# A change to a kernel

A Trainium2 kernel in raw Bass. Each change is traced through the code before it is run; then its result is given, and at the end why.

## The inputs

From the reference program:

~~~python
D_MODEL = 1024
BATCH = 1
SEQ = 512
DEPTH = 2
CTX_LEN = 256
GRID_W = 64
D_MIX = D_MODEL
D_CONV = D_MIX // 2
CONV_WIDTH = 31
H_MLSTM = 4
D_MLSTM = D_MIX - D_CONV
HD_MLSTM = D_MLSTM // H_MLSTM
MLSTM_CHUNK = 64
N_GATES = 4
EVEN_IN = 2 * D_CONV + 4 * D_MLSTM + N_GATES * H_MLSTM
D_POOL = D_MIX // 4
POOL_WINDOWS = (2, 4, 8, 16)
POOL_GROUP = D_POOL // len(POOL_WINDOWS)
HEAD_DIM = 128
N_Q_HEADS = (D_MIX - D_POOL) // HEAD_DIM
N_KV_HEADS = 2
Q_PER_KV = N_Q_HEADS // N_KV_HEADS
D_Q = N_Q_HEADS * HEAD_DIM
D_KV = N_KV_HEADS * HEAD_DIM
ODD_IN = D_POOL + D_Q + 2 * D_KV
Q_BLOCK = 128
ROPE_THETA = 10000.0
D_FF = 256 * ((8 * D_MODEL // 3 + 255) // 256)
FFN_CONV_WIDTH = 3
N_EVEN = (DEPTH + 1) // 2
N_ODD = DEPTH // 2
EPS = 1e-6
ADA_STD = 0.5
kernel_name = 'hybrid_conv_mlstm_pool_gqa_dit_block'
~~~

The reference program's inputs, by name, type and shape:

~~~text
x: float32 [1, 512, 1024]
c: float32 [1, 1024]
ctx: float32 [1, 256, 1024]
c_ctx: float32 [1024]
ada_w: float32 [2, 1024, 6144]
ada_b: float32 [2, 6144]
mix_pre_g: float32 [2, 1024]
mix_post_g: float32 [2, 1024]
ffn_pre_g: float32 [2, 1024]
ffn_post_g: float32 [2, 1024]
ffn_w_in: float32 [2, 1024, 5632]
ffn_conv_w: float32 [2, 3, 2816]
ffn_w_out: float32 [2, 2816, 1024]
even_w_in: float32 [1, 1024, 3088]
even_w_out: float32 [1, 1024, 1024]
conv_dw_w: float32 [1, 31, 512]
conv_ln_g: float32 [1, 512]
conv_ln_b: float32 [1, 512]
mlstm_gate_b: float32 [1, 4, 4]
mlstm_norm_g: float32 [1, 512]
odd_w_in: float32 [1, 1024, 1536]
odd_w_out: float32 [1, 1024, 1024]
pool_w: float32 [1, 4, 64, 64]
pool_scale: float32 [1, 256]
q_norm_g: float32 [1, 128]
k_norm_g: float32 [1, 128]
~~~

## The kernel

This version passes the check below. Parts that the changes do not touch are left out, as marked.

~~~python
from collections import namedtuple
from contextlib import ExitStack
import numpy as np
import concourse.bass as bass
from concourse import mybir
F32 = mybir.dt.float32
F32R = mybir.dt.float32r
ALU = mybir.AluOpType
ACT = mybir.ActivationFunctionType
AX = mybir.AxisListType
P = 128
D = 1024
KD = D // P
LAT = 512
# ... lines 15 to 35 left out
G_LEN = T + 4
class Once:
    def __enter__(self):
        return 0
    def __exit__(self, *_):
        return False
class Steps:
    def __init__(self, eng, sem):
        self.eng, self.sem, self.count, self.reg, self.per, self.first = eng, sem, 0, None, 0, 0
    def done(self, ins):
        self.count += 1
        ins.then_inc(self.sem, 1)
        return self.value()
    def value(self):
        return self.count if self.reg is None else self.reg * self.per + self.count
    def wait(self, value=None):
        self.eng.wait_ge(self.sem, self.value() if value is None else value)
    def loop(self, reg, per):
        self.reg, self.per, self.first = reg, per, self.count
    def end(self, trips):
        assert self.count - self.first == self.per, (self.count - self.first, self.per)
        self.count = self.first + self.per * trips
        self.reg = None
def turns(eng, count):
    return eng.Fori(0, count) if count > 1 else Once()
def plan():
    order = [("cond", 1, 0), ("vec", 1, 0), ("xt", 1, 0), ("ada", 1, 0), ("conv", 4, 2), ("gate", 1, 2), ("qkov", 7, 2),
             ("turned", 2, 0), ("o", 1, 2), ("mlstm", 2, 0), ("out0", 1, KD)]
    for l in range(2):
        if l:
            order += [("in1", 4, 2), ("kin", 1, 2), ("vin", 1, 2), ("att", 2, 0), ("out1", 1, KD)]
        for g, size in enumerate(FFN_GROUPS):
            order += [(f"up{l}{g}", size, 2), (f"down{l}{g}", 1, size)]
    unit, granule, u, n = {}, {}, 0, 0
    for name, units, granules in order:
        unit[name], granule[name] = u, n
        u += units
        n += units * granules
    return unit, granule, n
def token_stages():
    stages, tiles, granules, sums, squares, chain = {}, 0, 0, 0, 0, 0
    for name, nt, ktiles in (("out0", NT, KD), ("down00", NT, 8), ("down01", NT, 8), ("down02", NT, 6),
                             ("out1", NL, KD), ("down10", NL, 8), ("down11", NL, 8), ("down12", NL, 6)):
        edge = name in ("out0", "down02", "out1", "down12")
        stages[name] = TokenStage(nt, ktiles // 2, edge, tiles, granules, sums, squares, chain)
        tiles += 2 * nt - 1
        granules += 2 * (ktiles // 2 - 1)
        sums += 2 * nt if name in ("down02", "down12") else 0
        squares += 2 * nt if edge else 0
        chain += nt if edge else 0
    return stages
EDGES = ("out0", "down02", "out1", "down12")
Chunk = namedtuple("Chunk", "vectors seq per_seq cols per_cols")
FIRST = Chunk((0,), 4, 2, 0, 1), Chunk((1,), 5, 2, 0, 1)
SECOND = Chunk((0,), 12, 0, 3, 0), Chunk((1,), 13, 0, 3, 0)
THIRD = Chunk((0,), 14, 2, 4, 2), Chunk((0,), 15, 2, 5, 2)
FOURTH = Chunk((0,), 20, 0, 10, 0), Chunk((0,), 21, 0, 11, 0)
N_SEQ = 22
EVEN = [Chunk((0, 1), q, 0, 4 + q, 0) for q in range(2)]
TAKEN = {FIRST: 2, SECOND: 8, THIRD: 10, FOURTH: 16}
BESIDE = {"out0": (2, 0, 8), "down00": (10, 0, 10)}
SEGMENTS = (((0, 0, 1, None), (0, 1, 3, FIRST), (1, 0, 1, SECOND), (1, 1, 3, THIRD), (2, 0, 1, FOURTH), (2, 1, 2, None)),
            tuple((g, 0, size // 2, None) for g, size in enumerate(FFN_GROUPS)))
TokenStage = namedtuple("TokenStage", "nt half edge tiles granules sums squares chain")
ORDER = (4, 5, 0, 1, 2, 3)
def mlstm_steps():
    steps, e = [], 0
    for s in ORDER:
        if s < NL:
            of_tile = [(0, s * P, LAT), (1, 0, (s + 1) * P)]
        else:
            of_tile = [(0, 0, LAT), (0, s * P, T), (1, 0, LAT), (1, LAT, (s + 1) * P)]
        steps.append([(e + n, x) for n, x in enumerate(of_tile)])
        e += len(of_tile)
    return steps
STEPS = mlstm_steps()
TOUCHES = [[(q, d, t) for q in range(NT) for _, (d, t0, t1) in STEPS[q] for t in range(t0 // P, t1 // P)
            if (6 * d + t) // 3 == b] for b in range(4)]
FIRST_TOUCH = [x[0] for x in TOUCHES]
LAST_TOUCH = [x[-1] for x in TOUCHES]
ITEMS = [("S", 0, q) for q in range(6)]
ITEMS += [("X", h - 1, 0) if q == "X" else ("S", h, q) for h in range(1, HEADS) for q in (0, 1, 2, "X", 3, 4, 5)]
ITEMS += [("X", HEADS - 1, 0)]
ADA_PARTS = {(0, 4): (0, 1), (0, 5): (2, 3), (2, 1): (0, 1, 2, 3)}
ADA_PARTS |= {(h, q): (q - 2,) for h in (1, 3) for q in range(2, 6)}
def build(nc, a, out):
    U, G, N_GRANULES = plan()
    TOK = token_stages()
    ctx = ExitStack()
    with ctx:
        used = {}
        def sem(name):
            if name not in used:
                used[name] = ctx.enter_context(nc.semaphore(name))
            return used[name]
        base = (nc.sbuf_base + 31) // 32 * 32
        top = nc.sbuf_usable_end
        at = [base]
        def place(name, shape, dt=F32, offset=None):
            size = int(np.prod(shape[1:])) * (2 if dt == mybir.dt.bfloat16 else 4)
            if offset is None:
                offset = at[0]
                at[0] += (size + 31) // 32 * 32
                assert at[0] <= top, (name, at[0] - top)
            assert offset + size <= top, name
            return nc.alloc_sbuf_tensor_at(name, shape, dt, offset=offset)
        x = place("x", [P, NT, D])
        H0 = at[0]
        h_hi = place("h_hi", [P, KD, T], F32R)
        h_lo = place("h_lo", [P, KD, T], F32R)
        RAW = at[0]
        raw = place("raw", [P, 2, 4, 256])
        W_HI = at[0]
        w_hi = place("w_hi", [P, 4, 4, 256], F32R)
        W_LO = at[0]
        w_lo = place("w_lo", [P, 4, 4, 256], F32R)
        ident = place("ident", [P, P])
        ones = place("ones", [P, P])
        vec0 = place("vec0", [P, 92])
        vec1 = place("vec1", [P, 84])
        ffn_cw = place("ffn_cw", [P, 2, 66])
        dw_w = place("dw_w", [P, TAPS, 4])
        mods = place("mods", [P, 2, 6, KD, 2])
        cond = place("cond", [P, KD, 2])
        small = place("small", [P, 72])
        st, yroot, xroot = (small[:, 12 * q:12 * q + 12].rearrange("p (q j) -> p q j", q=2) for q in range(3))
        ysq = small[:, 36:48].rearrange("p (j q) -> p j q", q=2)
        xsq, eps, gate_b, mark = small[:, 48:54], small[:, 54:55], small[:, 55:57], small[:, 57:69]
        ADA = at[0]
        ada_w = place("ada_w", [P, 4, 2, 512])
        ada_acc = place("ada_acc", [P, 512])
        A0 = at[0]
        ARENA = top // 32 * 32 - A0
        assert ARENA >= 83960, ARENA
        qkov = place("qkov", [P, 16, T], offset=A0)
        negM = place("negM", [P, 2, 2, T], offset=A0 + 8 * T * 4)
        sig_b = place("sig_b", [P, 4, T], offset=A0 + 8 * T * 4)
        v_tok = place("v_tok", [P, NT, HEADS, VW], offset=A0 + 49152)
        EP0 = A0 + 49152 + 12384
        probs_012 = place("probs_012", [P, 3, LAT], offset=EP0)
        rows = place("rows", [P, 6, T], offset=A0 + 49152)
        ln_sq = [place(f"ln_sq{t}", [P, T], offset=ADA + 8192 + 3072 * t if t < 2 else A0 + 30720 + 3072 * (t - 2))
                 for t in range(4)]
        U0 = EP0 + 6144
        conv_u = place("conv_u", [P, 5, U_LEN], offset=U0)
        ln_root = place("ln_root", [P, T], offset=ADA + 2048)
        probs_3 = place("probs_3", [P, LAT], offset=U0 + 4 * U_LEN * 4)
        probs = [probs_012[:, 0, :], probs_012[:, 1, :], probs_012[:, 2, :], probs_3[:, :]]
        h_tok = place("h_tok", [P, NT, P], offset=ADA + 5120)
        merged = place("merged", [P, T], offset=ADA + 8192)
        sq_junk = place("sq_junk", [P, NT, P], offset=ADA + 11264)
        gcols = place("gcols", [P, 4, NT, 8], offset=ADA)
        den = place("den", [P, 2, 4, 3], offset=ADA + 1024)
        hss = place("hss", [P, 2, NT], offset=ADA + 1280)
        hid_hi = place("hid_hi", [P, 8, T], F32R, offset=A0)
        hid_lo = place("hid_lo", [P, 8, T], F32R, offset=A0 + 24576)
        y = place("y", [P, NT, D], offset=A0 + 49152)
        SCR = A0 + 73728
        gpad = place("gpad", [P, 2, G_LEN], offset=SCR)
        hid = place("hid", [P, 8, T], offset=A0 + 24576)
        xn = [place(f"xn{b}", [P, D], offset=SCR + 4096 * b) for b in range(2)]
        tb = [place(f"tb{b}", [P, KD, P], offset=A0 + 18432 + 24576 * b) for b in range(2)]
        junk = place("junk", [P, 512], offset=A0 + 22528)
        junk_x = place("junk_x", [P, D], mybir.dt.bfloat16, offset=A0 + 47104)
        junk_0 = place("junk_0", [P, D], offset=H0)
        gates = [place("gates00", [P, 2, D], offset=A0), place("gates01", [P, 2, D], offset=ADA),
                 place("gates10", [P, 1, D], offset=ADA + 1024), place("gates11", [P, 1, D], offset=ADA + 5120)]
        ada_0 = place("ada_0", [P, 6, KD, 2 * P], offset=A0)
# ... lines 204 to 229 left out
        acc = ctx.enter_context(nc.psum_tensor("acc", [P, 2, 2, 2 * 512], F32))
        m_dram = nc.dram_tensor("m_rows", (2, HEADS, T), F32, kind="Internal").ap()
        g_dram = nc.dram_tensor("g_rows", (6, D), F32, kind="Internal").ap()
# ... lines 233 to 241 left out
        adam_full = [sem("adam_full0"), sem("adam_full1")]
# ... lines 243 to 260 left out
        w_even_out = a["even_w_out"][0].rearrange("(k p) n -> p k n", p=P)
# ... lines 262 to 310 left out
        def load_unit(sp, n, w, col, i=0):
            for part in range(2):
                load(sp, n + part, w[:, 4 * part:4 * part + 4, bass.ds(col, 256)], i)
# ... lines 314 to 319 left out
        def load_ada(sp, seq, l, cols, i=0, per=0):
            for part in range(4):
                sp.wait_ge(ada_used, 4 * seq + part + 1 + 4 * per * i)
                sp.dma_start(ada_w[:, part], w_ada[l][:, 2 * part:2 * part + 2, bass.ds(cols * 512, 512)]
                             ).then_inc(ada_full[part], 16)
        @block.sync
        def _(sp):
            sp.dma_start(ident[:, :], a["identity"]).then_inc(sem("ident_in"), 16)
            for s, name in enumerate(("c", "c_ctx")):
                src = a["c"][0] if name == "c" else a["c_ctx"]
                sp.dma_start(vrows[KD * s:KD * (s + 1), 5, :], src.rearrange("(r p) -> r p", p=P)).then_inc(sem("cond_in"), 16)
            for j in range(NT):
                src = a["x"][0, j * P:(j + 1) * P] if j < NL else a["ctx"][0, (j - NL) * P:(j - NL + 1) * P]
                sp.dma_start(x[:, j, :], src).then_inc(x_in[j], 16)
            def load_ada_0(first, end):
                for o in range(first, end):
                    c = o // 2 + 4 * (o % 2)
                    if o >= 6:
                        sp.wait_ge(ada0_sums, o - 5)
                    sp.dma_start(ada_0[:, o % 6], w_ada[0][:, :, c * 256:(c + 1) * 256]).then_inc(ada0_in[o], 16)
            load_ada_0(0, 6)
            n = G["conv"]
            load(sp, n, w_even[:, 0:4, 512:768])
            load_ada_0(6, 7)
            load(sp, n + 1, w_even[:, 4:8, 512:768])
            load_ada_0(7, 8)
            for q in range(4):
                sp.dma_start(gate_b[4 * (q // 2):4 * (q // 2) + 4, 1 - q % 2:2 - q % 2],
                             a["mlstm_gate_b"][0, q].rearrange("(h o) -> h o", o=1)).then_inc(sem("gate_b_in"), 16)
            load_unit(sp, n + 2, w_even, 0)
            load_ada(sp, 0, 0, 4)
            load_unit(sp, n + 4, w_even, 768)
            load_ada(sp, 1, 0, 5)
            load_unit(sp, n + 6, w_even, 256)
            for part in range(2):
                n = G["gate"] + part
                sp.wait_ge(low, n + 3)
                for q, (dst, src) in enumerate(((0, 4), (4, 12), (32, 0), (36, 8))):
                    if q == 3:
                        sp.wait_ge(sem("gate_parts"), 48 * (part + 1))
                    sp.dma_start(raw[:, n % 2, :, dst:dst + 4],
                                 w_even[:, 4 * part:4 * part + 4, GATE_COL + src:GATE_COL + src + 4]
                                 ).then_inc(raw_full[n % 2] if q == 3 else sem("gate_parts"), 16)
            for j in range(7):
                if j == 5:
                    sp.wait_ge(sem("rows_ready"), 1)
                    for d in range(2):
                        sp.dma_start(m_dram[d], rows[4 * d:4 * d + 4, 1 + d, :]).then_inc(sem("m_out"), 16)
                load_unit(sp, G["qkov"] + 2 * j, w_even, 1024 + 256 * j)
            load_unit(sp, G["o"], w_even, 1024 + 256 * 7)
            for k in range(4):
                load_token(sp, "out0", w_even_out, 0, k)
            def load_ada_m(first, end):
                for e in range(first, end):
                    for half in range(2):
                        if e:
                            sp.wait_ge(adam_used, 2 * (e - 1) + half + 1)
                        else:
                            sp.wait_ge(low, G["out0"] + 8)
                        sp.dma_start(ada_m[:, half], w_ada[0][:, 4 * half:4 * half + 4, (12 + e) * 256:(13 + e) * 256]
                                     ).then_inc(adam_full[half], 16)
            sp.wait_ge(sem("m_out"), 32)
            sp.wait_ge(unit_done, U["turned"] + 2)
            for h in range(HEADS):
                if h == 1:
                    sp.wait_ge(sem("ln_var"), 1)
                if h >= 2:
                    sp.wait_ge(sem("p_used"), 16 * (h - 1))
                sp.dma_start(negM[:, h % 2], m_dram[:, h, :].partition_broadcast(P)).then_inc(sem(f"m_in{h % 2}"), 16)
                load_ada_m(h, h + 1)
            def gate_rows(row, l, comp, streams):
                for s in range(streams):
                    sp.dma_start(g_dram[row + s].rearrange("(k p) -> p k", p=P), mods[:, l, comp, :, s],
                                 allow_slow_non_contiguous=True).then_inc(gates_out, 16)
            def gates_everywhere(row, dst, streams):
                for s in range(streams):
                    sp.dma_start(dst[:, s, :], g_dram[row + s].partition_broadcast(P)).then_inc(gates_in, 16)
            def load_beside(name, w, first, order):
                seq, l, cols = BESIDE[name]
                for what, k in order:
                    if what == "k":
                        load_token(sp, name, w, first, k)
                    else:
                        load_ada(sp, seq + k, l, cols + k)
            sp.wait_ge(adam_used, 8)
            load_beside("out0", w_even_out, 0, (("k", 4), ("k", 5)))
            sp.wait_ge(gates_set, 1)
            gate_rows(0, 0, 2, 2)
            load_beside("out0", w_even_out, 0, (("c", 0), ("c", 1), ("k", 6)))
            sp.wait_ge(gates_out, 32)
            gates_everywhere(0, gates[0], 2)
            load_beside("out0", w_even_out, 0, (("k", 7),))
            for l in range(2):
                if l:
                    w = w_odd
                    for j in range(2):
                        load_unit(sp, G["in1"] + 2 * j, w, 256 * j)
                    sp.wait_ge(unit_done, U["in1"])
                    sp.dma_start(rotw[:, 0, :], a["rotate"]).then_inc(sem("rotw_in"), 16)
                    for dst, name in ((rope, "rope"), (icnt, "pool_count")):
                        sp.dma_start(dst[:, :, :], a[name].rearrange("a p t -> p a t")).then_inc(sem("tab_in"), 16)
                    sp.wait_ge(sem("poolw_zero"), 1)
                    for g in range(4):
                        lo = 64 * (g % 2)
                        sp.dma_start(poolw[lo:lo + 64, g // 2, lo:lo + 64], a["pool_w"][0, g]).then_inc(sem("tab_in"), 16)
                    for j in range(2, 4):
                        load_unit(sp, G["in1"] + 2 * j, w, 256 * j)
                    load_unit(sp, G["kin"], w, 1024)
                    load_unit(sp, G["vin"], w, 1280)
                    sp.wait_ge(x_new, 2 * NT)
                    gates_everywhere(4, gates[2], 1)
                    gates_everywhere(5, gates[3], 1)
                    for k in range(KD):
                        load_token(sp, "out1", w_odd_out, 0, k)
                firsts = [sum(FFN_GROUPS[:g]) for g in range(3)]
                def load_up(g, off, j, i=0):
                    load_unit(sp, G[f"up{l}{g}"] + 4 * off + 2 * j, w_ffn_in[l],
                              i * 256 + ((firsts[g] + 2 * off) * P + j * D_FF), i=i)
                def up_and_chunk(g, off, j, chunk, i):
                    load_ada(sp, chunk.seq, 1, chunk.per_cols * i + chunk.cols, i, chunk.per_seq)
                    load_up(g, off + 1, j, i)
                ahead = False
                for g, off, count, chunks in SEGMENTS[l]:
                    first, name, w = firsts[g], f"down{l}{g}", w_ffn_out[l]
                    if chunks:
                        if not ahead:
                            for j in range(2):
                                load_up(g, off, j)
                        if count > 1:
                            with turns(sp, count - 1) as i:
                                for j in range(2):
                                    up_and_chunk(g, off, j, chunks[j], i)
                        last = off + count == FFN_GROUPS[g] // 2
                        i = count - 1
                        for j, c in enumerate(chunks):
                            load_ada(sp, c.seq, 1, c.per_cols * i + c.cols, i, c.per_seq)
                            if last:
                                for k in (2 * j, 2 * j + 1):
                                    load_token(sp, name, w, first, k)
                            else:
                                load_up(g, off + count, j)
                    elif ahead:
                        with turns(sp, count - 1) as i:
                            for j in range(2):
                                load_up(g, off + 1, j, i)
                    else:
                        with turns(sp, count) as i:
                            for j in range(2):
                                load_up(g, off, j, i)
                    ahead = bool(chunks)
                    if off + count < FFN_GROUPS[g] // 2:
                        continue
                    begun = 4 if chunks else 0
                    ahead = False
                    if not l and g == 2:
                        sp.wait_ge(ada_used, 4 + 4 * N_SEQ)
                        sp.wait_ge(gates_set, 2)
                        gate_rows(2, 0, 5, 2)
                        sp.wait_ge(gates_out, 64)
                        gates_everywhere(2, gates[1], 2)
                    if name in BESIDE:
                        load_beside(name, w, first, (("c", 0), ("k", 4), ("k", 5), ("c", 1), ("k", 6), ("k", 7)))
                    else:
                        for k in range(begun, FFN_GROUPS[g]):
                            load_token(sp, name, w, first, k)
                    if not l and g == 2:
                        sp.wait_ge(gates_set, 3)
                        gate_rows(4, 1, 2, 1)
                        gate_rows(5, 1, 5, 1)
                        sp.wait_ge(gates_out, 96)
            for j in range(NL):
                sp.wait_ge(x_new, TOK["down12"].chain + j + 1)
# ... lines 492 to 501 left out
        def beside_columns(pe, name, e):
            pe.wait_ge(ada_used, 4 * (BESIDE[name][0] + e) + 8)
            for q in range(4):
                for x_ in range(2):
                    at_ = 8 * e + 2 * q + x_
                    last = nc.tensor.matmul(bank(1 - U[name] % 2, 1, 0)[:, at_:at_ + 1], sums_of[x_][:, q * P:(q + 1) * P],
                                            ones[:, 0:1], start=True, stop=True)
            last.then_inc(cols_used, 1)
        def product(pe, u, n, rhs, ready, segs=SEGS[T], i=0, ada=None, of=None, halves=(0, 1), amid=None):
            s = u % 2
            psum_free(pe, u, i)
            for part in range(2):
                slot = (n + part) % 4
                pe.wait_ge(low, n + part + 5 + 4 * i)
                for kk in range(4):
                    k = 4 * part + kk
                    ready(k)
                    for m in halves:
                        c = slice(m * P, (m + 1) * P)
                        for q, (w, x_) in enumerate(((w_hi, rhs[0]), (w_hi, rhs[1]), (w_lo, rhs[0]))):
                            for t0, t1 in segs:
                                last = nc.tensor.matmul(acc[:, s, m, t0:t1], w[:, slot, kk, c], x_[:, k, t0:t1],
                                                        start=(k == 0 and q == 0), stop=(k == KD - 1 and q == 2))
                if amid and not part:
# ... lines 526 to 529 left out
        def first_products(pe, u, n, rhs, segs, ready, between):
            for e, (t0, t1) in enumerate(segs):
                for x in range(2):
# ... lines 533 to 535 left out
                    for part in range(2):
                        m_ = n + 2 * x + part
                        if not e:
                            pe.wait_ge(low, m_ + 5)
                        if not x and not part:
                            ready(e)
                        for kk in range(4):
                            k = 4 * part + kk
                            for m in range(2):
                                c = slice(m * P, (m + 1) * P)
                                for q, (w, x_) in enumerate(((w_hi, rhs[0]), (w_hi, rhs[1]), (w_lo, rhs[0]))):
                                    last = nc.tensor.matmul(acc[:, s, m, t0:t1], w[:, m_ % 4, kk, c], x_[:, k, t0:t1],
# ... lines 548 to 560 left out
        def token_products(pe, name, lhs, ready):
            t, d, n = TOK[name], U[name], G[name]
            nt, half = t.nt, t.half
            def step(a, g, j):
                m_ = n + a * half + g
                for kk in range(2):
                    k = 2 * g + kk
                    for q, (w, x_) in enumerate(((w_hi, lhs[0]), (w_lo, lhs[0]), (w_hi, lhs[1]))):
                        last = nc.tensor.matmul(tile_bank(name, a, j), x_[:, k, j * P:(j + 1) * P],
# ... lines 570 to 612 left out
        def _(pe):
# ... lines 614 to 621 left out
            pe.wait_ge(sem("vec_in"), 16 * N_VECTORS)
            pe.wait_ge(sem("ones_set"), 1)
            psum_free(pe, U["vec"])
            for b, (n, m, col) in enumerate(((92, 0, 0), (84, 0, 128), (66, 0, 256), (66, 0, 384), (124, 1, 0))):
                last = transpose(acc[:, U["vec"] % 2, m, col:col + n], vrows[0:n, b, :], n)
            last.then_inc(unit_done, 1)
            u, v = U["xt"], U["ada"]
            psum_free(pe, u)
            psum_free(pe, v)
            def ada_0_sums(o):
                pe.wait_ge(ada0_in[o], 16)
                c = 512 * (o // 2 % 2) + 256 * (o % 2)
                for k in range(KD):
                    last = nc.tensor.matmul(acc[0:2, v % 2, o // 4, c:c + 256], cond[:, k, :], ada_0[:, o % 6, k, :],
                                            start=(k == 0), stop=(k == KD - 1))
                last.then_inc(ada0_sums, 1)
            def ada_0_cols(p):
                pe.wait_ge(ada0_rows, p + 1)
                for c in range(4):
                    at_ = 512 * (p % 2) + 2 * c
                    last = transpose(acc[:, v % 2, p // 2, at_:at_ + 2], ada_r[0:2, c * P:(c + 1) * P], 2)
                last.then_inc(ada0_cols if p < 3 else unit_done, 1)
            for j in range(NT):
                if j >= 2:
                    pe.wait_ge(xt_taken, j - 1)
                pe.wait_ge(xn_ready, j + 1)
                for k in range(KD):
                    c = 512 * (j % 2) + (k % 4) * P
                    last = transpose(acc[:, u % 2, k // 4, c:c + P], xn[j % 2][:, k * P:(k + 1) * P])
                last.then_inc(xt_full if j < NT - 1 else unit_done, 1)
                ada_0_sums(j)
                if j in (2, 4):
                    ada_0_cols(j // 2 - 1)
            ada_0_sums(6)
            ada_0_cols(2)
            ada_0_sums(7)
            ada_0_cols(3)
            h = (h_hi, h_lo)
            for j in range(4):
                product(pe, U["conv"] + j, G["conv"] + 2 * j, h, always if j else lambda k: pe.wait_ge(h0_ready, k + 1),
                        ada=EVEN[j - 1] if j in (1, 2) else None, of=sums_even[j - 1] if j in (1, 2) else None)
            product(pe, U["gate"], G["gate"], h, always, halves=(0,))
            for j in range(7):
                product(pe, U["qkov"] + j, G["qkov"] + 2 * j, h, always)
            u = U["turned"]
            psum_free(pe, u)
            pe.wait_ge(sem("rows_ready"), 1)
            for x_, row in enumerate((5, 0, 3, 4)):
                for j in range(NT):
                    c = (x_ * NT + j) * 8
                    last = transpose(acc[:, u % 2, 0, c:c + 8], rows[0:8, row, j * P:(j + 1) * P], 8)
            for j in range(NT):
                if j == 3:
                    last.then_inc(unit_done, 1)
                    u += 1
                    psum_free(pe, u)
                for hd in range(HEADS):
                    last = transpose(v_bank(j)[:, hd * P:(hd + 1) * P], qkov[:, 8 + hd, j * P:(j + 1) * P])
            last.then_inc(unit_done, 1)
            def spread_sums(src, slot, ready):
                for t in range(4):
                    ready(t)
                    for (t0, t1), c in zip(SEGS[T], (HALF, U_CTX)):
                        last = nc.tensor.matmul(acc[:, 1, slot, t0:t1], ones[:, :], src(t, t0, t1, c),
                                                start=(t == 0), stop=(t == 3))
                return last
            def conv_mean():
                psum_free(pe, U["mlstm"])
                pe.wait_ge(sem("conv_done"), 1)
                spread_sums(lambda t, t0, t1, c: conv_u[:, t, c:c + t1 - t0], 0, always).then_inc(sem("ln_mean"), 1)
            product(pe, U["o"], G["o"], h, always, amid=conv_mean)
            u = U["mlstm"]
            pe.wait_ge(sem("v_ones"), 1)
            def weigh(hd, q):
                for e, (d, t0, t1) in STEPS[q]:
                    pe.wait_ge(sem("p_ready"), 16 * hd + e + 1)
                    for t in range(t0 // P, t1 // P):
                        b, c = divmod(6 * d + t, 3)
                        dst = acc[:, 0, b // 2, (b % 2) * 512 + c * VW:(b % 2) * 512 + (c + 1) * VW]
                        last = nc.tensor.matmul(dst, probs[e % 4][:, t * P - t0:t * P - t0 + P], v_tok[:, ORDER[q], hd, :],
                                                start=(q, d, t) == FIRST_TOUCH[b], stop=(q, d, t) == LAST_TOUCH[b],
                                                skip_group_check=True)
                    last.then_inc(sem("p_used"), 1)
            def ada_part(hd, q):
                x_, half = divmod(q, 2)
                c = 944 + 4 * hd + 2 * x_
                if not x_:
                    pe.wait_ge(adam_full[half], 16 * (hd + 1))
                for kk in range(4):
                    last = nc.tensor.matmul(acc[:, 0, 1, c:c + 2], ada_m[:, half, kk, x_ * P:(x_ + 1) * P], cond[:, 4 * half + kk, :],
                                            start=False, stop=(half == 1 and kk == 3), skip_group_check=True)
                if x_:
                    last.then_inc(adam_used, 1)
            pending = None
            for z, (kind, hd, q) in enumerate(ITEMS):
                if (kind == "X" or z == 1) and pending:
                    weigh(*pending)
                    pending = None
                if z >= 2:
                    was, of, q_ = ITEMS[z - 2]
                    if was == "S":
                        pe.wait_ge(sem("p_ready"), 16 * of + STEPS[q_][-1][0] + 1)
                    else:
                        pe.wait_ge(sem("merged_ready"), of + 1)
                elif not z:
                    pe.wait_ge(sem("conv_centred"), 4)
                else:
                    pe.wait_ge(sem("ln_rooted"), 1)
                if kind == "S":
                    for t0, t1 in (SEGS[T] if ORDER[q] >= NL else SEGS[LAT]):
                        last = nc.tensor.matmul(acc[:, 1, z % 2, t0:t1], qkov[:, 4 + hd, ORDER[q] * P:(ORDER[q] + 1) * P],
                                                qkov[:, hd, t0:t1], start=True, stop=True)
                else:
                    pe.wait_ge(sem("hn_ready"), hd + 1)
                    for j in range(NT):
                        last = transpose(acc[:, 1, z % 2, j * P:(j + 1) * P], h_tok[:, j, :])
                if z < len(ITEMS) - 1:
                    last.then_inc(sem("slot_full"), 1)
                else:
                    last.then_inc(unit_done, 2)
                if pending:
                    if pending[1] == 0 and hd:
                        pe.wait_ge(sem("sums_read"), hd)
                    weigh(*pending)
                pending = (hd, q) if kind == "S" else None
                if not z:
                    spread_sums(lambda t, t0, t1, c: ln_sq[t][:, t0:t1], 1, lambda t: pe.wait_ge(sem("ln_sq_ready"), t + 1)
                                ).then_inc(sem("ln_var"), 1)
                    psum_free(pe, U["mlstm"] + 1)
                if kind == "S":
                    for part in ADA_PARTS.get((hd, q), ()):
                        ada_part(hd, part)
            def tile_wait(name, e):
                pe.wait_ge(h_tile, TOK[name].chain + 2 * e + 2)
            def ffn(l, edge, tokens):
                segs, nt = SEGS[tokens], tokens // P
                for g, off, count, chunks in SEGMENTS[l]:
                    if not off:
                        if g:
                            pe.wait_ge(tile_free, TOK[f"down{l}{g - 1}"].tiles + nt + 2)
                        else:
                            first_products(pe, U[f"up{l}0"], G[f"up{l}0"], h, [(256 * e, 256 * e + 256) for e in range(nt // 2)],
                                           lambda e: tile_wait(edge, e), lambda e: None if e else turn(pe, edge, nt - 1))
                            off, count = off + 1, count - 1
                    u, n = U[f"up{l}{g}"] + 2 * off, G[f"up{l}{g}"] + 4 * off
                    if count:
                        with turns(pe, count) as i:
                            for j in range(2):
                                product(pe, u + j, n + 2 * j, h, always, segs=segs, i=i, ada=chunks[j] if chunks else None, of=sums_of[j:])
                    if off + count == FFN_GROUPS[g] // 2:
                        hid0 = sum(FFN_GROUPS[:g]) // 2 + FT // 2 * l
                        token_products(pe, f"down{l}{g}", (hid_hi, hid_lo),
                                       lambda k: pe.wait_ge(sem("hid_ready"), hid0 + k // 2 + 1))
            token_products(pe, "out0", h, lambda k: pe.wait_ge(sem("conv_low") if k < 4 else h_ready, k % 4 + 1))
            ffn(0, "out0", T)
            first_products(pe, U["in1"], G["in1"], h, [(0, 256), (256, 512)], lambda e: tile_wait("down02", e),
                           lambda e: turn(pe, "down02", NT - 2 + e) if e < 2 else None)
            own, other = U["in1"] % 2, 1 - U["in1"] % 2
            def head_sums(first_tile, end_tile, to):
                for m in range(first_tile, end_tile):
                    pe.wait_ge(sem("asq_ready"), m + 1)
                    tiles, first = (NL, NL * (m - first_tile)) if m < N_Q else (NT, NT * (m - N_Q))
                    for j in range(tiles):
                        last = nc.tensor.matmul(to[:, first + j:first + j + 1], asq[:, m % 2, j * P:(j + 1) * P],
                                                ones[:, 0:1], start=True, stop=True)
                    last.then_inc(sem("asq_used"), 1)
            def rotated(v, s_):
                pe.wait_ge(sem("rotw_ready"), 2)
                for m in range(2):
                    x_ = inb[:, 2 + 2 * v + m, :] if v < 3 else kT[:, m, 0:LAT]
                    last = nc.tensor.matmul(bank(s_, m, 1), rotw[:, 1 + v // 3, :], x_, start=True, stop=True)
                last.then_inc(sem("rot_full"), 1)
            def heads_01():
                q = TOK["down02"].chain + NT
                pe.wait_ge(t_ready, KD + q)
                pe.wait_ge(t_other, q)
                head_sums(0, 2, bank(other, 0, 1))
                rotated(0, own)
            def heads_23():
                pe.wait_ge(sem("rot_taken"), 1)
                pe.wait_ge(sem("sums_taken"), 1)
                head_sums(2, 4, bank(own, 0, 1))
                rotated(1, other)
            def heads_45():
                psum_free(pe, U["vin"])
                pe.wait_ge(sem("rot_taken"), 2)
                head_sums(4, 6, bank(other, 0, 0))
                rotated(2, other)
            product(pe, U["in1"] + 2, G["in1"] + 4, h, always, segs=SEGS[LAT], amid=heads_01)
            product(pe, U["in1"] + 3, G["in1"] + 6, h, always, segs=SEGS[LAT], amid=heads_23)
            tile_wait("down02", 2)
            pe.wait_ge(sem("sums_taken"), 2)
            product(pe, U["kin"], G["kin"], h, always, amid=heads_45)
            u, n = U["vin"], G["vin"]
            psum_free(pe, u)
            pe.wait_ge(low, n + 6)
            pe.wait_ge(sem("sums_taken"), 3)
            for j in range(NT):
                if j == 2:
                    pe.wait_ge(sem("rot_taken"), 3)
                c = slice((j % 4) * 256, (j % 4) * 256 + 256)
                for k in range(KD):
                    slot = (n + k // 4) % 4
                    for q, (w, x) in enumerate(((w_hi, h_hi), (w_hi, h_lo), (w_lo, h_hi))):
                        last = nc.tensor.matmul(acc[:, u % 2, j // 4, c], x[:, k, j * P:(j + 1) * P], w[:, slot, k % 4, :],
                                                start=(k == 0 and q == 0), stop=(k == KD - 1 and q == 2))
                if j == NT - 1:
                    last.then_inc(unit_done, 1)
                if j == 0:
                    psum_free(pe, U["att"])
                    pe.wait_ge(sem("pooled"), 1)
                    for m in range(2):
                        last = nc.tensor.matmul(bank(own, m, 0), poolw[:, m, :], pu[:, m, 8:8 + LAT], start=True, stop=True)
                    last.then_inc(sem("pool_full"), 1)
                if j == 1:
# ... lines 837 to 883 left out
        def _(act):
# ... lines 885 to 1124 left out
            for kind, hd, q in ITEMS:
                if kind == "S":
# ... lines 1127 to 1132 left out
                            act.wait_ge(sem("p_used"), 16 * hd + e - 3)
# ... lines 1134 to 1148 left out
                        act.wait_ge(sem("p_used"), 16 * (hd + 1))
                        nc.scalar.activation(den[:, 0], acc[:, 0].rearrange("p m (b c) -> p (m b) c", b=2)[:, :, HD:3 * VW:VW],
                                             ACT.Abs).then_inc(sem("den_abs"), 1)
# ... lines 1152 to 1189 left out
            edge("out0", 0, 3)
# ... lines 1191 to 1252 left out
        def _(dve):
# ... lines 1254 to 1257 left out
            def ada_sums(c, of, i=0):
# ... lines 1259 to 1261 left out
                for k in range(KD):
                    if k % 2 == 0:
                        dve.wait_ge(ada_full[k // 2], 16 * (seq + 1) + 16 * c.per_seq * i)
                    for e, x_ in enumerate(c.vectors):
                        w, scale = ada_w[:, k // 2, k % 2, :], cond[:, k, x_:x_ + 1]
# ... lines 1267 to 1330 left out
            def first_half(name, g):
# ... lines 1332 to 1341 left out
                if name in BESIDE:
# ... lines 1343 to 1347 left out
                    if name == "out0":
# ... lines 1349 to 1531 left out
            for t in range(4):
                for (t0, t1), c in conv_segs:
                    x_ = conv_u[:, t, c:c + t1 - t0]
                    last = nc.vector.scalar_tensor_tensor(x_, acc[:, 1, 0, t0:t1], -1.0 / 512, x_, ALU.mult, ALU.add)
# ... lines 1536 to 1539 left out
            def conv_normed(t):
                sd.wait()
                dve.wait_ge(sem("ln_sq_ready"), 4)
                for (t0, t1), c in conv_segs:
                    x_ = conv_u[:, t, c:c + t1 - t0]
                    last = vt(x_, x_, ln_root[:, t0:t1], ALU.mult)
# ... lines 1546 to 1556 left out
            for z, (kind, hd, q) in enumerate(ITEMS):
# ... lines 1558 to 1561 left out
                if kind == "X":
# ... lines 1563 to 1593 left out
                    dve.wait_ge(sem("den_abs"), hd + 1)
# ... lines 1595 to 1689 left out
            edge("out0", 0, 3, 32)
# ... lines 1691 to 1709 left out
            def rotary(v, s_, m):
# ... lines 1711 to 1713 left out
                x_ = inb[:, 2 + 2 * v + m, :] if v < 3 else kT[:, m, 0:LAT]
                g = vec1[:, 82 + v // 3:83 + v // 3]
                ins = vt(rt1[:, m, :], bank(s_, m, 1), rope[:, 1, :], ALU.mult)
                sd.done(nc.vector.scalar_tensor_tensor(x_, x_, g, rope[:, 0, :], ALU.mult, ALU.mult))
# ... lines 1718 to 1724 left out
                sd.done(vt(x_, x_, rt1[:, m, :], ALU.add))
# ... lines 1726 to 1808 left out
        def _(pool):
# ... lines 1810 to 1819 left out
            for kind, hd, q in ITEMS:
                if kind == "S":
# ... lines 1822 to 1857 left out
def kernel(**inputs):
# ... lines 1859 to 1862 left out
    for name, x in [(n, inputs[n]) for n in _INS] + list(constants().items()):
        x = np.ascontiguousarray(x)
        arrays[f"in_{name}"] = x
        a[name] = nc.dram_tensor(f"in_{name}", x.shape, mybir.dt.from_np(x.dtype), kind="ExternalInput").ap()
    out = nc.dram_tensor("out_x", (1, LAT, D), F32, kind="ExternalOutput").ap()
# ... lines 1868 to 1870 left out
~~~

## The check

Each version is built for the chip and then run in the instruction-level simulator with its race detector on. The run must end, and the outputs must be finite and agree with the reference within bounds. A version can fail by a data race, a semaphore race, a deadlock, NaN or inf, wrong values, a read of memory that it has not written, or a refusal by the build. The simulator fills memory that was never written with NaN and refuses most reads of bytes that still belong to an earlier tile. The race detector takes semaphore waits and drains, with what follows from them, as order. Queue order serves between TensorE's matmuls and transposes, except in the row-tile case below; on another engine it does not order a compute instruction's write after an earlier compute instruction's read, whatever the distance. It also counts as data races, when nothing orders them, two engines on one PSUM bank and 32-partition quadrant, reads included; two matmuls from different row tiles of one tiling mode into one bank and quadrant; and two Pool instructions in which different Q7 cores both read or both write the same 16 partitions, the cores being counted from each operand's start partition. A wait on an engine's compute instruction covers its earlier compute instructions. Most reads of SBUF or PSUM bytes last written under another tensor's name are refused, padding included.

## Change 1, to the kernel above

~~~diff
--- before.py
+++ after.py
@@ -116,8 +116,7 @@
 ITEMS = [("S", 0, q) for q in range(6)]
 ITEMS += [("X", h - 1, 0) if q == "X" else ("S", h, q) for h in range(1, HEADS) for q in (0, 1, 2, "X", 3, 4, 5)]
 ITEMS += [("X", HEADS - 1, 0)]
-ADA_PARTS = {(0, 4): (0, 1), (0, 5): (2, 3), (2, 1): (0, 1, 2, 3)}
-ADA_PARTS |= {(h, q): (q - 2,) for h in (1, 3) for q in range(2, 6)}
+ADA_AHEAD = {1: 0, 2: 1, 3: 3}
 def build(nc, a, out):
     U, G, N_GRANULES = plan()
     TOK = token_stages()
@@ -702,11 +701,11 @@
                                                 start=(q, d, t) == FIRST_TOUCH[b], stop=(q, d, t) == LAST_TOUCH[b],
                                                 skip_group_check=True)
                     last.then_inc(sem("p_used"), 1)
-            def ada_part(hd, q):
+            def ada_part(e, q):
                 x_, half = divmod(q, 2)
-                c = 944 + 4 * hd + 2 * x_
+                c = 944 + 4 * e + 2 * x_
                 if not x_:
-                    pe.wait_ge(adam_full[half], 16 * (hd + 1))
+                    pe.wait_ge(adam_full[half], 16 * (e + 1))
                 for kk in range(4):
                     last = nc.tensor.matmul(acc[:, 0, 1, c:c + 2], ada_m[:, half, kk, x_ * P:(x_ + 1) * P], cond[:, 4 * half + kk, :],
                                             start=False, stop=(half == 1 and kk == 3), skip_group_check=True)
@@ -741,6 +740,8 @@
                     last.then_inc(unit_done, 2)
                 if pending:
                     if pending[1] == 0 and hd:
+                        for part in range(4):
+                            ada_part(ADA_AHEAD[hd], part)
                         pe.wait_ge(sem("sums_read"), hd)
                     weigh(*pending)
                 pending = (hd, q) if kind == "S" else None
@@ -748,9 +749,9 @@
                     spread_sums(lambda t, t0, t1, c: ln_sq[t][:, t0:t1], 1, lambda t: pe.wait_ge(sem("ln_sq_ready"), t + 1)
                                 ).then_inc(sem("ln_var"), 1)
                     psum_free(pe, U["mlstm"] + 1)
-                if kind == "S":
-                    for part in ADA_PARTS.get((hd, q), ()):
-                        ada_part(hd, part)
+                if (kind, hd, q) == ("S", 2, 1):
+                    for part in range(4):
+                        ada_part(2, part)
             def tile_wait(name, e):
                 pe.wait_ge(h_tile, TOK[name].chain + 2 * e + 2)
             def ffn(l, edge, tokens):
~~~

### Trace

1. The diff, in order.
 - `ADA_PARTS` is removed. `ADA_AHEAD = {1: 0, 2: 1, 3: 3}` maps a head to a column block e.
 - `ada_part(hd, q)` becomes `ada_part(e, q)`. It touches PSUM `acc[:, 0, 1, c:c+2]` with c = 944 + 4e + 2x_, and the semaphores `adam_full[half]` and `adam_used`.
 - In the `if pending:` branch, at `pending[1] == 0 and hd`, four `ada_part(ADA_AHEAD[hd], part)` calls are placed before `pe.wait_ge(sem("sums_read"), hd)`.
 - The old calls after scores are replaced by four calls of `ada_part(2, part)` at item ("S", 2, 1).

2. Places where the parts run. `ITEMS` holds z=0..5 for head 0, then z=6 ("S",1,0), z=7 ("S",1,1), z=8 ("S",1,2), z=9 ("X",0,0). At z=6 pending is (0,5), so `weigh(0,5)` runs. At z=7 pending is (1,0) and hd=1, so e=0 runs before `weigh(1,0)`. For head 2, at ("S",2,1), e=1 runs, then `weigh(2,0)`, then e=2. For head 3, at ("S",3,1), e=3 runs. All four blocks are covered once, giving 8 increments of `adam_used`, which is what `sp.wait_ge(adam_used, 8)` expects.

3. Do the accumulation bits still serve? Columns 944 to 959 of `acc[:,0,1]` lie in 512..1023, which is `weigh`'s bank b=3. `weigh` issues start=True there at FIRST_TOUCH[3]. With q=0, s=4, STEPS[0] includes (1, 0, 512), whose t=3 gives (6+3)//3 = 3, so the first touch is (0,1,3), once per head. The parts use start=False. The Trainium skill on PSUM says such a matmul overwrites where the bit is clear and adds where it is set, and that a first matmul clears bits over the whole bank but not data.
 - e=0 at z=7: head 0's first touch cleared columns 944..947, and nothing has set them since, so its first matmuls overwrite. Its two halves run as parts 0,1 and 2,3 with no start=True between them. Sound.
 - e=1: its columns 948..951 are untouched and clear.
 - e=2 runs after `weigh(2,0)`'s clear, with no later clear inside its group.
 - e=3 likewise, before `weigh(3,0)`.
 Later clears keep the data. The values are right.

4. Can the DMA chain lock? SP does, per h, the negM load and then `load_ada_m(h, h+1)`, whose halves wait `adam_used >= 2(e-1)+half+1`.
 - h=0: e=0 waits only on `low`.
 - h=1: negM for head 1 goes out after `ln_var`, then e=1 waits for 1 and 2, which arrive at z=7. The probabilities of head 1 need negM 1, already issued.
 - h=2: `p_used >= 16` is met at z=6. negM 2 is issued, then e=2 waits for 3 and 4, given by e=1's parts 2 and 3 at ("S",2,1). That call waits `adam_full >= 32`, fed by the e=1 load, which needs only z=7.
 - `ada_part(2, ...)` then waits 48, fed by the e=2 load just released. It closes after a DMA latency.
 - h=3: `p_used >= 32` is met by `weigh(1,5)` at ("S",2,0). negM 3 goes out, e=3 waits for 5 and 6 from e=2, and ("S",3,1) waits 64.
 No cycle appears, and no buffer half is reloaded before its readers' increment: part 2 is the last reader of half 0 and part 3 of half 1.

5. Who else touches bank 3 at z=7? After head 0 the scalar engine runs `act.wait_ge(sem("p_used"), 16 * (hd + 1))` and then `nc.scalar.activation(den[:, 0], acc[:, 0]...[:, :, HD:3 * VW:VW], ACT.Abs).then_inc(sem("den_abs"), 1)`. The view `p m (b c) -> p (m b) c` with b=2 spans all four banks of `acc[:, 0]`, bank 3 included, on all 128 partitions. The vector engine continues after `den_abs`; its own reads of the sums are in lines left out. The PE's printed guard for reuse is `sum_read`, that is `sem("sums_read") >= hd`.

6. Is the new write ordered with that read by something other than `sums_read`? The waits of the PE between `weigh(0,5)` at z=6 and the first part at z=7 are:
 - z-2 = 5, item ("S",0,5): `p_ready >= 16*0 + 15 + 1 = 16`. `weigh(0,5)` already needed this value, and the Abs read needs `p_used` 16 that `weigh(0,5)` then posts. So the wait precedes the read and does not cover it.
 - `adam_full[0] >= 16` and `adam_full[1] >= 16`: the e=0 load waited only for `low`, long before.
 - `weigh(1,0)`'s `p_ready >= 17` and `sums_read >= 1` come after the parts.
 In the other direction, the Abs read waits for `p_used` 16, posted before the parts, so nothing holds it until the parts are done.

7. Do disjoint columns help? Parts write 944..947, and Abs reads column HD of each VW-wide group. The bytes differ, but the check counts two engines on one bank and quadrant, reads included. The skill's PSUM page says that a TensorE write with a ScalarE read of one bank and quadrant collides even at disjoint columns. A matmul with 128 output partitions covers every quadrant. The suspicion stands.

8. Heads 2 and 3 repeat it. Before e=1, `adam_full >= 32` comes from a load released by `adam_used` 1 and 2 at z=7, not by head 1's sums being read. Before e=3, the load follows `p_used >= 32` and `adam_used` 5 and 6, none of them later than head 2's Abs. The z-2 waits are `p_ready` of the previous head's last step, again before the Abs. The e=2 block sits after `sums_read >= 2` and `weigh(2,0)`, so it is covered. Step 5's name `sum_read` should read `sums_read`.

9. Weighing. Accumulation bits, values and DMA handshakes hold. The fault is the bank-3 write of e=0 at z=7, issued before the `sums_read` wait and unordered with the scalar engine's Abs read of head 0 (and again for e=1 and e=3). Absence of order holds on every schedule, so a PSUM race report is forecast first.

Verdict before the run: it fails with a data race (chance of passing: 4 in 100).

### Result

The version failed with a data race.

~~~text
PsumBankConflict: PSUM bank conflict (core 0): Activation READ(acc) and the earlier PE WRITE(acc) both use PSUM bank 3, partitions 0-31, and nothing orders them: the earlier instruction is PE instruction #1476 and engine Activation is only synchronized with PE instructions through #1466.
Prior Instruction I-2526 :  PE Matmult out=[dt.float32@acc_set+1968:[[4096, 128], [1, 2]]] in=[dt.float32@cond_62_set+14:[[16, 128], [1, 2]], dt.float32@ada_m_104_set+1792:[[2048, 128], [1, 128]]] start_tensor_calc=False stop_tensor_calc=True tile_size=(128, 128) tile_position=(0, 0) 
Current Instruction I-8304 : ACT Activation wait:S[p_used]>=16 out=[dt.float32@den_83_set:[[24, 128], [1, 12]]] in=[dt.float32@acc_set+128:[[4096, 128], [512, 4], [129, 3]], 0, 1, 0] func=ActivationFunctionType.Abs  update:S[den_abs]++1
~~~

## Trying a fix

Steps 6 to 8 found it: the Abs read I-8304, ordered with the PE only through #1466, meets #1476, an `ada_part` matmul in bank 3. For e=0, 1 and 3 the parts need `sums_read >= hd` first; every bank of `acc[:, 0]` is read, so other columns cannot help.

~~~diff
--- before.py
+++ after.py
@@ -741,7 +741,7 @@
                 if pending:
                     if pending[1] == 0 and hd:
+                        pe.wait_ge(sem("sums_read"), hd)
                         for part in range(4):
                             ada_part(ADA_AHEAD[hd], part)
-                        pe.wait_ge(sem("sums_read"), hd)
                     weigh(*pending)
                 pending = (hd, q) if kind == "S" else None
~~~

The wait that already guards `weigh(hd, 0)` in all four banks now also precedes the parts for e=0, 1 and 3. No count changes, and the bits stay clear until the parts write. The new risk is a cycle: `sums_read` must not need these parts. negM for head hd is issued before the load that waits for them, so none shows. Left-out users of `ada_m` remain a small risk. Chance of passing: 93 in 100.

The patched version passed the check.

The run bears out that the early place before the `sums_read` wait was the fault, and that the new order brings no cycle; it was not run on a chip. The lines that post `sums_read` are left out, so it is the run, not the printed code, that shows this wait to cover the Abs read. It is a cure. The blocks stay grouped at their new places, but those for e=0, 1 and 3 no longer run ahead of that wait. They could also stand after `weigh(*pending)`, as e=2 does. No run tested these three blocks apart.

## Why change 1 failed

The deciding rule, stated by the check and by the Trainium skill's PSUM page, is bank × quadrant, reads included. By that page a chip is exposed as well: a TensorE write and a ScalarE read that overlap in time collide even at disjoint columns, with wrong data read.

Before the change, block 0 ended before `weigh(0, 5)` posted its last `p_used`. Blocks 1 to 3 came after their head's `sums_read` wait and before its last `weigh`.

The trace in hindsight. Steps 5 to 8 decided it, and they hold: the Abs view covers bank 3, its printed wait is on `p_used`, and the parts precede the `sums_read` wait. Step 8 itself corrects the name `sum_read` from step 5. The result settles the doubt about disjoint columns and confirms the pair for block 0. The repeats for e=1 and e=3 follow from the code, but no run reported them; the patched version orders all three. The accumulation bits and DMA chain of steps 3 and 4 recount correctly. The failing run did not test them, and the passing run of the patched version, which keeps the blocks in the same items, agrees with them. Step 5 left the vector engine's own reads to omitted lines, and the finding did not need them.

To carry over. When matmuls are moved across a wait that protects a PSUM bank, list every other engine's read or write of that bank in the quadrants the matmuls write, even of other columns, and find the semaphore that orders each one before or after the new place.
